# Zero fill on the GpSimd engine of the padded key and value buffers, both blocks

A Trainium2 kernel in raw Bass, reviewed for correctness before it was run.

## The reference

~~~python
import jax, jax.numpy as jnp
from jax import lax
import numpy as np
D_MODEL = 1024
BATCH = 1
SEQ = 256
DEPTH = 1
CHUNK = 64
PLE_DIM = 256
HEAD_DIM = 64
SWA_HEADS = 8
SWA_KV_HEADS = 2
SWA_GROUP = SWA_HEADS // SWA_KV_HEADS
WINDOW = 128
SWA_BLOCK = WINDOW
FOX_HEADS = 8
FOX_BLOCK = 128
D_FF = 4 * D_MODEL
N_BRANCH = 2
RMS_EPS = 1e-6
SWA_Q = SWA_HEADS * HEAD_DIM
SWA_KV = SWA_KV_HEADS * HEAD_DIM
FOX_W = FOX_HEADS * HEAD_DIM
GATE_W = N_BRANCH * D_MODEL
SPLIT_POINTS = tuple(np.cumsum([SWA_Q, SWA_KV, SWA_KV, FOX_W, FOX_W, FOX_W, FOX_HEADS]).tolist())
D_IN = SPLIT_POINTS[-1] + GATE_W
def alibi_slopes(n_heads):
    return jnp.asarray(np.array([2.0 ** (-8.0 * (h + 1) / n_heads) for h in range(n_heads)], dtype=np.float32))
def rms_norm(x, g):
    x32 = x.astype(jnp.float32)
    y = x32 * lax.rsqrt(jnp.mean(jnp.square(x32), axis=-1, keepdims=True) + RMS_EPS)
    return (y * g.astype(jnp.float32)).astype(x.dtype)
def sliding_window_attention(q, k, v, sinks):
    B, S = q.shape[0], q.shape[1]
    nb = S // SWA_BLOCK
    SB = SWA_BLOCK
    qb = q.reshape(B, nb, SB, SWA_KV_HEADS, SWA_GROUP, HEAD_DIM)
    kb = k.reshape(B, nb, SB, SWA_KV_HEADS, HEAD_DIM)
    vb = v.reshape(B, nb, SB, SWA_KV_HEADS, HEAD_DIM)
    def band(t):
        prev = jnp.pad(t[:, :-1], ((0, 0), (1, 0), (0, 0), (0, 0), (0, 0)))
        return jnp.concatenate([prev, t], axis=2)
    k_band, v_band = band(kb), band(vb)
    s = jnp.einsum('bnqkgd,bnskd->bnkgqs', qb, k_band).astype(jnp.float32) * (HEAD_DIM ** -0.5)
    qi = jnp.arange(SB)[:, None] + SB
    si = jnp.arange(2 * SB)[None, :]
    chunk_diff = qi // CHUNK - si // CHUNK
    band_ok = (chunk_diff >= 0) & (chunk_diff <= WINDOW // CHUNK)
    real_key = (jnp.arange(nb)[:, None, None] > 0) | (si >= SB)[None]
    mask = band_ok[None] & real_key
    slopes = alibi_slopes(SWA_HEADS).reshape(SWA_KV_HEADS, SWA_GROUP)
    alibi = -slopes[:, :, None, None] * jnp.abs(qi - si).astype(jnp.float32)
    s = jnp.where(mask[None, :, None, None], s + alibi[None, None], -jnp.inf)
    sink = jnp.broadcast_to(sinks.astype(jnp.float32).reshape(SWA_KV_HEADS, SWA_GROUP)[None, None, :, :, None, None],
                            s.shape[:-1] + (1,))
    probs = jax.nn.softmax(jnp.concatenate([s, sink], axis=-1), axis=-1)[..., :-1]
    out = jnp.einsum('bnkgqs,bnskd->bnqkgd', probs.astype(v.dtype), v_band)
    return out.reshape(B, S, SWA_Q)
def forgetting_attention(q, k, v, f_logit):
    B, S = q.shape[0], q.shape[1]
    nb = S // FOX_BLOCK
    log_f = jax.nn.log_sigmoid(f_logit.astype(jnp.float32))
    c = jnp.cumsum(log_f, axis=1)
    c_k = c.transpose(0, 2, 1)
    kh = k.transpose(0, 2, 1, 3)
    vh = v.transpose(0, 2, 1, 3)
    q_blocks = q.reshape(B, nb, FOX_BLOCK, FOX_HEADS, HEAD_DIM).transpose(1, 0, 3, 2, 4)
    c_blocks = c.reshape(B, nb, FOX_BLOCK, FOX_HEADS).transpose(1, 0, 3, 2)
    k_pos = jnp.arange(S)
    scale = HEAD_DIM ** -0.5
    def one_block(args):
        qb, cq, n = args
        s = jnp.einsum('bhqd,bhsd->bhqs', qb, kh).astype(jnp.float32) * scale
        s = s + cq[..., None] - c_k[:, :, None, :]
        q_pos = n * FOX_BLOCK + jnp.arange(FOX_BLOCK)
        s = jnp.where((k_pos[None, :] <= q_pos[:, None])[None, None], s, -jnp.inf)
        probs = jax.nn.softmax(s, axis=-1)
        return jnp.einsum('bhqs,bhsd->bhqd', probs.astype(vh.dtype), vh)
    out = lax.map(one_block, (q_blocks, c_blocks, jnp.arange(nb, dtype=jnp.int32)))
    return out.transpose(1, 0, 3, 2, 4).reshape(B, S, FOX_W)
def first_inputs(seed: int = 0) -> dict:
    key = jax.random.key(seed)
    ks = jax.random.split(key, 18)
    def dense(k, fan_in, fan_out):
        return jax.random.normal(k, (DEPTH, fan_in, fan_out), jnp.float32) * fan_in ** -0.5
    def gain(k, shape):
        return 1.0 + 0.02 * jax.random.normal(k, shape, jnp.float32)
    return {
        "x": jax.random.normal(ks[0], (BATCH, SEQ, D_MODEL), jnp.float32),
        "p": jax.random.normal(ks[1], (DEPTH, BATCH, SEQ, PLE_DIM), jnp.float32),
        "g_mix": gain(ks[2], (DEPTH, D_MODEL)),
        "w_in": dense(ks[3], D_MODEL, D_IN),
        "b_forget": 3.0 + 0.5 * jax.random.normal(ks[4], (DEPTH, FOX_HEADS), jnp.float32),
        "swa_sinks": 0.5 * jax.random.normal(ks[5], (DEPTH, SWA_HEADS), jnp.float32),
        "w_br_swa": dense(ks[6], SWA_Q, D_MODEL),
        "w_br_fox": dense(ks[7], FOX_W, D_MODEL),
        "w_mix_out": dense(ks[8], D_MODEL, D_MODEL),
        "g_mlp": gain(ks[9], (DEPTH, D_MODEL)),
        "w_ff1": dense(ks[10], D_MODEL, D_FF),
        "w_ff2": dense(ks[11], D_FF, D_MODEL),
        "g_ple": gain(ks[12], (DEPTH, D_MODEL)),
        "w_ple_gate": dense(ks[13], D_MODEL, D_MODEL),
        "w_ple_proj": dense(ks[14], PLE_DIM, D_MODEL),
        "g_final": gain(ks[15], (D_MODEL,)),
    }
def first_block(x, p, g_mix, w_in, b_forget, swa_sinks, w_br_swa, w_br_fox, w_mix_out,
              g_mlp, w_ff1, w_ff2, g_ple, w_ple_gate, w_ple_proj, g_final):
    B, S = x.shape[0], x.shape[1]
    h = x
    for i in range(DEPTH):
        u = rms_norm(h, g_mix[i])
        z = u @ w_in[i]
        q_a, k_a, v_a, q_b, k_b, v_b, f_b, gate_logits = jnp.split(z, SPLIT_POINTS, axis=-1)
        y_a = sliding_window_attention(
            q_a.reshape(B, S, SWA_HEADS, HEAD_DIM),
            k_a.reshape(B, S, SWA_KV_HEADS, HEAD_DIM),
            v_a.reshape(B, S, SWA_KV_HEADS, HEAD_DIM),
            swa_sinks[i]) @ w_br_swa[i]
        y_b = forgetting_attention(
            q_b.reshape(B, S, FOX_HEADS, HEAD_DIM),
            k_b.reshape(B, S, FOX_HEADS, HEAD_DIM),
            v_b.reshape(B, S, FOX_HEADS, HEAD_DIM),
            f_b + b_forget[i]) @ w_br_fox[i]
        gates = jax.nn.sigmoid(gate_logits).reshape(B, S, N_BRANCH, D_MODEL)
        mixed = gates[:, :, 0] * y_a + gates[:, :, 1] * y_b
        h = h + mixed @ w_mix_out[i]
        u = rms_norm(h, g_mlp[i])
        h = h + jnp.square(jax.nn.relu(u @ w_ff1[i])) @ w_ff2[i]
        ple_gate = jax.nn.sigmoid(rms_norm(h, g_ple[i]) @ w_ple_gate[i])
        h = h + ple_gate * (p[i] @ w_ple_proj[i])
    return rms_norm(h, g_final)
N_HEADS_A = 8
HEAD_DIM_A = 64
ROT_DIM = HEAD_DIM_A // 4
ROPE_THETA = 500000.0
N_HEADS_IDX = 8
HEAD_DIM_IDX = 64
TOPK_MAX = 256
Q_BLOCK = 128
N_HEADS_R = 4
HEAD_DIM_RK = 128
HEAD_DIM_RV = 256
RET_CHUNK = 128
RET_THETA = 10000.0
D_FF_2 = 2816
NORM_EPS = 1e-6
NEG = -1e30
SPLIT_SIZES = (
    N_HEADS_A * HEAD_DIM_A,
    N_HEADS_A * HEAD_DIM_A,
    N_HEADS_A * HEAD_DIM_A,
    N_HEADS_IDX * HEAD_DIM_IDX,
    HEAD_DIM_IDX,
    N_HEADS_IDX,
    N_HEADS_R * HEAD_DIM_RK,
    N_HEADS_R * HEAD_DIM_RK,
    N_HEADS_R * HEAD_DIM_RV,
    N_HEADS_R * HEAD_DIM_RV,
    D_MODEL,
    D_MODEL,
)
D_IN_2 = sum(SPLIT_SIZES)
def _rmsnorm(x, w):
    xf = x.astype(jnp.float32)
    y = xf * lax.rsqrt(jnp.mean(xf * xf, axis=-1, keepdims=True) + NORM_EPS)
    return (y * w.astype(jnp.float32)).astype(x.dtype)
def _rope_tables(seq_len, dim, theta):
    inv = 1.0 / (theta ** (jnp.arange(0, dim, 2, dtype=jnp.float32) / dim))
    ang = jnp.arange(seq_len, dtype=jnp.float32)[:, None] * inv[None, :]
    return jnp.cos(ang), jnp.sin(ang)
def _rotate(x, cos, sin):
    x1, x2 = jnp.split(x, 2, axis=-1)
    cs, sn = cos[:, None, :], sin[:, None, :]
    return jnp.concatenate([x1 * cs - x2 * sn, x1 * sn + x2 * cs], axis=-1).astype(x.dtype)
def _partial_rope(x, cos, sin):
    return jnp.concatenate([_rotate(x[..., :ROT_DIM], cos, sin), x[..., ROT_DIM:]], axis=-1)
def _dsa_attention(q, k, v, iq, ik, iw, topk):
    B, S, H, Dh = q.shape
    n_blk = S // Q_BLOCK
    kpos = jnp.arange(S)
    ikf = ik.astype(jnp.float32)
    idx_scale = HEAD_DIM_IDX ** -0.5
    w_scale = N_HEADS_IDX ** -0.5
    att_scale = Dh ** -0.5
    def block(i):
        start = i * Q_BLOCK
        qb = lax.dynamic_slice_in_dim(q, start, Q_BLOCK, axis=1)
        iqb = lax.dynamic_slice_in_dim(iq, start, Q_BLOCK, axis=1).astype(jnp.float32)
        iwb = lax.dynamic_slice_in_dim(iw, start, Q_BLOCK, axis=1).astype(jnp.float32)
        qpos = start + jnp.arange(Q_BLOCK)
        causal = kpos[None, :] <= qpos[:, None]
        s_h = jnp.einsum('bqhd,bsd->bqhs', iqb, ikf) * idx_scale
        score = jnp.einsum('bqh,bqhs->bqs', iwb * w_scale, jax.nn.relu(s_h))
        score = jnp.where(causal[None], score, NEG)
        _, idx = lax.top_k(score, topk)
        valid = idx <= qpos[None, :, None]
        kg = jax.vmap(lambda kb, ib: kb[ib])(k, idx)
        vg = jax.vmap(lambda vb, ib: vb[ib])(v, idx)
        logits = jnp.einsum('bqhd,bqkhd->bqhk', qb, kg).astype(jnp.float32) * att_scale
        logits = jnp.where(valid[:, :, None, :], logits, NEG)
        p = jax.nn.softmax(logits, axis=-1).astype(v.dtype)
        return jnp.einsum('bqhk,bqkhd->bqhd', p, vg)
    out = lax.map(block, jnp.arange(n_blk))
    return jnp.moveaxis(out, 0, 1).reshape(B, S, H, Dh)
def _retention(q, k, v):
    B, S, H, Dk = q.shape
    Dv = v.shape[-1]
    C = RET_CHUNK
    N = S // C
    log_g = jnp.log(1.0 - 2.0 ** (-5.0 - jnp.arange(H, dtype=jnp.float32)))
    qc = q.astype(jnp.float32).reshape(B, N, C, H, Dk)
    kc = k.astype(jnp.float32).reshape(B, N, C, H, Dk)
    vc = v.astype(jnp.float32).reshape(B, N, C, H, Dv)
    j = jnp.arange(C, dtype=jnp.float32)
    diff = j[:, None] - j[None, :]
    dmask = jnp.where(diff[None] >= 0,
                      jnp.exp(log_g[:, None, None] * jnp.maximum(diff, 0.0)[None]), 0.0)
    inner = jnp.einsum('bnihd,bnjhd->bnhij', qc, kc) * dmask[None, None]
    o_in = jnp.einsum('bnhij,bnjhe->bnihe', inner, vc)
    kdec = jnp.exp(log_g[:, None] * (C - 1.0 - j)[None, :])
    u = jnp.einsum('bnjhd,hj,bnjhe->bnhde', kc, kdec, vc)
    cdec = jnp.exp(log_g * C)[None, :, None, None]
    def step(r, u_n):
        return r * cdec + u_n, r
    _, r_prev = lax.scan(step, jnp.zeros((B, H, Dk, Dv), jnp.float32), jnp.moveaxis(u, 1, 0))
    r_prev = jnp.moveaxis(r_prev, 0, 1)
    qdec = jnp.exp(log_g[None, :] * (j + 1.0)[:, None])
    o_x = jnp.einsum('bnihd,bnhde->bnihe', qc, r_prev) * qdec[None, None, :, :, None]
    return (o_in + o_x).reshape(B, S, H, Dv).astype(v.dtype)
def _head_groupnorm(o, w):
    of = o.astype(jnp.float32)
    mu = jnp.mean(of, axis=-1, keepdims=True)
    var = jnp.mean(jnp.square(of - mu), axis=-1, keepdims=True)
    y = (of - mu) * lax.rsqrt(var + NORM_EPS)
    B, S, H, Dv = o.shape
    return (y.reshape(B, S, H * Dv) * w.astype(jnp.float32)).astype(o.dtype)
def second_inputs(seed: int = 0) -> dict:
    key = jax.random.key(seed)
    ks = jax.random.split(key, 16)
    f32 = jnp.float32
    D = D_MODEL
    def lin(k, fi, fo):
        return jax.random.normal(k, (fi, fo), f32) * fi ** -0.5
    def gain(k, n):
        return 1.0 + 0.02 * jax.random.normal(k, (n,), f32)
    return {
        "x": jax.random.normal(ks[0], (BATCH, SEQ, D), f32),
        "c": jax.random.normal(ks[1], (BATCH, D), f32),
        "w_ada": lin(ks[2], D, 6 * D) * 0.5,
        "b_ada": 0.01 * jax.random.normal(ks[3], (6 * D,), f32),
        "norm1_w": gain(ks[4], D),
        "w_in": lin(ks[5], D, D_IN_2),
        "w_attn_proj": lin(ks[6], N_HEADS_A * HEAD_DIM_A, D),
        "w_ret_proj": lin(ks[7], N_HEADS_R * HEAD_DIM_RV, D),
        "gn_w": gain(ks[8], N_HEADS_R * HEAD_DIM_RV),
        "w_out": lin(ks[9], D, D),
        "norm2_w": gain(ks[10], D),
        "w_ffn_gate": lin(ks[11], D, D_FF_2),
        "w_ffn_up": lin(ks[12], D, D_FF_2),
        "w_ffn_down": lin(ks[13], D_FF_2, D),
        "final_norm_w": gain(ks[14], D),
    }
def second_block(x, c, w_ada, b_ada, norm1_w, w_in, w_attn_proj, w_ret_proj, gn_w, w_out,
              norm2_w, w_ffn_gate, w_ffn_up, w_ffn_down, final_norm_w):
    B, S, D = x.shape
    topk = min(TOPK_MAX, S // 4)
    cos_a, sin_a = _rope_tables(S, ROT_DIM, ROPE_THETA)
    cos_r, sin_r = _rope_tables(S, HEAD_DIM_RK, RET_THETA)
    mod = jnp.dot(jax.nn.silu(c), w_ada) + b_ada
    shift1, scale1, gate1, shift2, scale2, gate2 = [m[:, None, :] for m in jnp.split(mod, 6, axis=-1)]
    for _ in range(DEPTH):
        h = _rmsnorm(x, norm1_w) * (1.0 + scale1) + shift1
        proj = jnp.dot(h, w_in)
        (qa, ka, va, iq, ik, iw, qr, kr, vr, gr, ga, gb) = jnp.split(
            proj, np.cumsum(SPLIT_SIZES)[:-1], axis=-1)
        qa = _partial_rope(qa.reshape(B, S, N_HEADS_A, HEAD_DIM_A), cos_a, sin_a)
        ka = _partial_rope(ka.reshape(B, S, N_HEADS_A, HEAD_DIM_A), cos_a, sin_a)
        va = va.reshape(B, S, N_HEADS_A, HEAD_DIM_A)
        iq = _partial_rope(iq.reshape(B, S, N_HEADS_IDX, HEAD_DIM_IDX), cos_a, sin_a)
        ik = _partial_rope(ik[:, :, None, :], cos_a, sin_a)[:, :, 0, :]
        att = _dsa_attention(qa, ka, va, iq, ik, iw, topk)
        y_a = jnp.dot(att.reshape(B, S, N_HEADS_A * HEAD_DIM_A), w_attn_proj)
        qr = _rotate(qr.reshape(B, S, N_HEADS_R, HEAD_DIM_RK), cos_r, sin_r)
        kr = _rotate(kr.reshape(B, S, N_HEADS_R, HEAD_DIM_RK), cos_r, sin_r) * (HEAD_DIM_RK ** -0.5)
        ret = _retention(qr, kr, vr.reshape(B, S, N_HEADS_R, HEAD_DIM_RV))
        y_r = jnp.dot(jax.nn.silu(gr) * _head_groupnorm(ret, gn_w), w_ret_proj)
        merged = jax.nn.sigmoid(ga) * y_a + jax.nn.sigmoid(gb) * y_r
        x = x + gate1 * jnp.dot(merged, w_out)
        h2 = _rmsnorm(x, norm2_w) * (1.0 + scale2) + shift2
        ffn = jnp.dot(jax.nn.silu(jnp.dot(h2, w_ffn_gate)) * jnp.dot(h2, w_ffn_up), w_ffn_down)
        x = x + gate2 * ffn
    return _rmsnorm(x, final_norm_w)
def setup_inputs(seed=0):
    out = dict(first_inputs(seed))
    for name, value in second_inputs(seed + 1).items():
        if name != "x":
            out[name + "_2"] = value
    return out
def reference(
    x, p, g_mix, w_in, b_forget, swa_sinks, w_br_swa, w_br_fox, w_mix_out, g_mlp, w_ff1, w_ff2,
    g_ple, w_ple_gate, w_ple_proj, g_final, c_2, w_ada_2, b_ada_2, norm1_w_2, w_in_2,
    w_attn_proj_2, w_ret_proj_2, gn_w_2, w_out_2, norm2_w_2, w_ffn_gate_2, w_ffn_up_2,
    w_ffn_down_2, final_norm_w_2,
):
    x = first_block(
        x, p, g_mix, w_in, b_forget, swa_sinks, w_br_swa, w_br_fox, w_mix_out, g_mlp, w_ff1,
        w_ff2, g_ple, w_ple_gate, w_ple_proj, g_final,
    )
    return second_block(
        x, c_2, w_ada_2, b_ada_2, norm1_w_2, w_in_2, w_attn_proj_2, w_ret_proj_2, gn_w_2,
        w_out_2, norm2_w_2, w_ffn_gate_2, w_ffn_up_2, w_ffn_down_2, final_norm_w_2,
    )
_drawn_inputs = setup_inputs
def setup_inputs(seed=0):
    import zlib
    import numpy as np
    out = dict(_drawn_inputs(seed))
    spreads = {}
    factors = {'g_mix': 6.805,
     'swa_sinks': 8.0,
     'g_mlp': 3.138,
     'g_ple': 132.809,
     'g_final': 2.716,
     'b_ada_2': 4.975,
     'norm1_w_2': 8.0,
     'gn_w_2': 8.0,
     'norm2_w_2': 8.0,
     'final_norm_w_2': 24.104}
    for name, (base, spread) in spreads.items():
        noise = np.random.default_rng([zlib.crc32(name.encode()), seed]).standard_normal(out[name].shape)
        drawn = base * np.exp(spread * noise) if base else spread * noise
        out[name] = __import__('jax').numpy.asarray(drawn.astype(out[name].dtype))
    for name, factor in factors.items():
        out[name] = (out[name] * factor).astype(out[name].dtype)
    return out
~~~

## The kernel before

This version failed with a data race:

~~~text
RaceCondition: Serialization hazard (Pool instruction with Q7 core 4 writing SBUF partitions 64-79 then Pool instruction with Q7 core 0 writing SBUF partitions 64-79): the earlier instruction is Pool instruction #8 and engine Pool is only synchronized with Pool instructions through #4 when the current instruction issues; two Q7 cores both reading, or both writing, the same 16 SBUF partitions at the same time can corrupt data and hang the Pool engine (seen on trn2 hardware). Make the Pool engine wait for the earlier instruction's completion before it issues the current one.
Earlier instruction:
I-599 :  PL Memset out=[dt.float32@small_set+58:[[768, 128], [1, 8]]] mode=Const constant=3204448256  update:S[neg_half]++1
Current instruction:
I-600 :  PL Memset out=[dt.float32@Z_set+1075712:[[16768, 64], [512, 2], [1, 256]]] mode=Const constant=0 
~~~

Parts that the change does not touch are left out, as marked.

~~~python
from contextlib import ExitStack
import numpy as np
import concourse.bass as bass
from concourse import mybir
P = 128
F32 = mybir.dt.float32
F32R = mybir.dt.float32r
BF16 = mybir.dt.bfloat16
ALU = mybir.AluOpType
ACT = mybir.ActivationFunctionType
AX = mybir.AxisListType
SEQ = 256
TILES = SEQ // P
D = 1024
KT = D // P
HD = 64
HEADS = 8
EPS = 1e-6
BIG = 1e30
LO_ROW = 64
TAKEN = -3e38
FAR = float(2.0 ** 100)
D_FF = 4096
D_FF_2 = 2816
R_HEADS = 4
R_DK = 128
R_DV = 256
TOPK = 64
KEYS = P + SEQ
TILE_KEYS = [(0, P), (P, KEYS)]
RAW = 8
SPLIT = 4
AHEAD = 3
FFN_RAW = 6
FFN_AHEAD = 2
SQUARE = [(half, kp) for k0 in (0, 2) for half in (0, 1) for kp in (k0, k0 + 1)]
V_GMIX, V_GMLP, V_GPLE, V_NORM1, V_NORM2, V_GN, V_BADA, V_C = 0, 8, 16, 24, 32, 40, 48, 96
V_ROWS = 104
C_IDENT = 0
C_SWA = 128
C_CAUSAL = C_SWA + KEYS
C_UPPER = C_CAUSAL + KEYS
C_COS_A = C_UPPER + P
C_SIN_A = C_COS_A + 16
C_COS_R = C_SIN_A + 16
C_SIN_R = C_COS_R + P
C_SLOPE = C_SIN_R + P
C_COLS = C_SLOPE + HEADS // 2
def constants():
# ... lines 50 to 52 left out
    for t, (k0, k1) in enumerate(TILE_KEYS):
# ... lines 54 to 57 left out
        c[:, C_CAUSAL + k0:C_CAUSAL + k1] = np.where(k <= a, 0.0, BIG)
    c[:, C_SLOPE:C_COLS] = 2.0 ** (2 * np.arange(HEADS // 2)[None, :] + 1 + q // HD)
    c[:, C_UPPER:C_UPPER + P] = q <= np.arange(P)[None, :]
    for dim, theta, c0, s0 in ((16, 500000.0, C_COS_A, C_SIN_A), (R_DK, 10000.0, C_COS_R, C_SIN_R)):
# ... lines 62 to 76 left out
SIGNALS = {
# ... lines 78 to 85 left out
    "lf_zero": "DVE: zeros under the forget logs", "tables": "DVE: float32r tables", "nsink": "DVE: minus the sinks",
    "neg_half": "Pool: exponent -1/2", "pads_zero": "Pool: zeros beside the heads' keys and values", "dve_chain": "DVE: results that its next instruction reads",
    "wt_done": "PE: banks transposed", "wt_hi": "ACT: their upper halves", "wt_lo": "DVE: their lower halves, the bank is free",
    "affine": "DVE: modulated contraction tiles", "affine_lo": "DVE: lower halves of modulated pairs",
# ... lines 90 to 98 left out
    "aT_hi": "ACT: pairs of heads, upper halves", "aT_lo": "DVE: pairs of heads, lower halves",
    "index_done": "PE: index heads' products", "index_relu": "ACT: their relu", "index_sum": "DVE: heads added", "selected": "DVE: mask of the selected keys",
    "kq_done": "PE: keys by queries", "decayed": "DVE: times the decay", "av_done": "PE: heads' outputs", "gvar": "DVE: variance + eps",
    "grstd": "Pool: rstd of the group norm", "gshift": "DVE: -mean * rstd", "og_done": "ACT: normed heads", "y_gated": "DVE: gated heads' tiles",
    "gr_done": "DVE: silu gates' tiles", "gn_half": "DVE: group norm's weight / 2",
# ... lines 104 to 131 left out
def build(nc, x, p, g_mix, w_in, b_forget, swa_sinks, w_br_swa, w_br_fox, w_mix_out, g_mlp, w_ff1, w_ff2,
# ... lines 133 to 146 left out
    U_BR = len(st.slot)
# ... lines 148 to 151 left out
    U_MO = len(st.slot)
    for half, kp in SQUARE:
        st.add([(0, 512, pair(w_mix_out[0], kp, 512 * half, 512))])
    U_FF = len(st.slot)
    for kp in range(4):
        st.add([(0, 512, pair(ff1, kp, 0, 512))])
    U_FFL = len(st.slot)
    FF_CHUNKS = D_FF // 512
# ... lines 160 to 164 left out
    U_FFE = len(st.slot)
    for kk in range(4):
        st.add([(0, 512, wide(ff2, 4 * (FF_CHUNKS - 1) + kk))])
    U_PP = len(st.slot)
    for kk in range(2):
        st.add([(0, 512, wide(w_ple_proj[0], kk))])
    U_PG = len(st.slot)
# ... lines 172 to 183 left out
    U_RP = len(st.slot)
# ... lines 185 to 187 left out
    U_WO = len(st.slot)
    for half, kp in SQUARE:
        st.add([(0, 512, pair(w_out_2, kp, 512 * half, 512))])
    U_FN = len(st.slot)
    FN_CHUNKS = D_FF_2 // 256
# ... lines 193 to 203 left out
    U_END = len(st.slot)
    U_FNL = U_FN + 4
    U_FNE = U_END - 2
# ... lines 207 to 209 left out
    with ExitStack() as ctx:
        def sb(name, shape, dt=F32):
            return ctx.enter_context(nc.sbuf_tensor(name, shape, dt))
        sems = {name: ctx.enter_context(nc.semaphore(name)) for name in SIGNALS}
# ... lines 214 to 223 left out
        nat = sb("nat", [P, 2, TILES, 512])
        junk = sb("junk", [P, 512], BF16)
        cst = sb("cst", [P, C_COLS])
        zero_r = sb("zero_r", [P, P], F32R)
        rstd_id = sb("rstd_id", [P, TILES, P])
        selected = sb("selected", [P, KEYS])
        one_row = sb("one_row", [P, 16], F32R)
        pick = sb("pick", [LO_ROW + HEADS, HEADS, P], F32R)
        cum = sb("cum", [LO_ROW + HEADS, SEQ], F32R)
        ones_r = sb("ones_r", [P, P], F32R)
        vrows = sb("vrows", [P, P])
        vec = sb("vec", [P, V_ROWS])
        small = sb("small", [P, 768])
        gate_b = sb("gate_b", [P, 2, D])
        Z = sb("Z", [P, 16768])
        ones = ones_r[:, :].bitcast(F32)
        ident = cst[:, C_IDENT:C_IDENT + P]
        causal = cst[:, C_CAUSAL:C_CAUSAL + KEYS]
        distance = cst[:, C_SWA:C_SWA + KEYS]
        upper = cst[:, C_UPPER:C_UPPER + P]
        at = [0]
        def sm(n):
            at[0] += n
            assert at[0] <= 768
            return small[:, at[0] - n:at[0]]
        rstd = sm(14).rearrange("p (k t) -> p k t", t=2)
        ms = sm(14).rearrange("p (k t) -> p k t", t=2)
        sq = sm(28).rearrange("p (k i t) -> p k i t", i=2, t=2)
        nr8 = sm(2)
        neg_half = sm(8).rearrange("p (k t) -> p k t", t=2)
        half_rstd = sm(4).rearrange("p (k t) -> p k t", t=2)
        sink = sm(8)
        nsink = sm(8)
        bf = sm(8)
        rmin = sm(48).rearrange("p (n t) -> p n t", t=2)
        psum_e = sm(48).rearrange("p (n t) -> p n t", t=2)
        rden = sm(48).rearrange("p (n t) -> p n t", t=2)
        esink = sm(16).rearrange("p (n t) -> p n t", t=2)
        fz = sm(16).rearrange("p (t n) -> p t n", t=2)
        fa = sm(16).rearrange("p (t n) -> p t n", t=2)
        lf = sm(2 * (LO_ROW + HEADS)).rearrange("p (t n) -> p t n", t=2)
        silu_c = sm(8)
        silu_now = sm(1)
        ctmp = sm(8)
        ada_col = sm(32)
        iw = sm(16).rearrange("p (t n) -> p t n", t=2)
        top8 = sm(16).rearrange("p (t n) -> p t n", t=2)
        gate_a1 = sm(8)
        gate_a2 = sm(8)
        bns = sm(48).rearrange("p (r t s) -> p r t s", r=4, t=2)
        mv = sm(16).rearrange("p (r t s) -> p r t s", r=4, t=2)
        gvar = sm(8).rearrange("p (r t) -> p r t", r=4)
        grstd = sm(8).rearrange("p (r t) -> p r t", r=4)
        gshift = sm(8).rearrange("p (r t) -> p r t", r=4)
        def z(c0, *dims):
            n = int(np.prod(dims))
            assert c0 + n <= Z.shape[1]
            v = Z[:, c0:c0 + n]
            if len(dims) == 2:
                v = v.rearrange("p (a b) -> p a b", a=dims[0])
            if len(dims) == 3:
                v = v.rearrange("p (a b c) -> p a b c", a=dims[0], b=dims[1])
            assert len(dims) <= 3
            return v
        prob = z(0, 2, KEYS)
        probT = z(768, 2, KEYS)
        qaT = z(1536, 4, SEQ)
        ka_pad = z(2560, 2, 2, SEQ)
        va_pad = z(3584, TILES, 5 * HD)
        qbT = z(4224, 4, SEQ)
        kb_pad = z(5248, 4, 2, SEQ)
        vb_pad = z(7296, TILES, 17 * HD)
        gates = z(9472, TILES, 2, D)
        ada_acc = z(0, 6 * D)
        ada_raw = z(6 * D, 4, 1536)
        p_sb = z(6 * D + 6144, TILES, SEQ)
        pg = z(8 * D, TILES, D)
        g_row = z(12800, D)
        pp0 = z(6 * D, 512)
        ada_rows = z(6 * D + 512, 512)[0:8, :]
        ada_hi, ada_lo = (v[:, :, :].rearrange("p k n -> p (k n)") for v in (xT_hi, xT_lo))
        ADA_PARTS = [((0, 0, 2 * D),), ((0, 3 * D, 2 * D),), ((0, 2 * D, D), (D, 5 * D, D))]
        iqT = z(1536, 4, SEQ)
        ik_pad = z(2560, 1, 2, SEQ)
        score = z(3072, KEYS)
        work = z(3456, KEYS)
        decay = z(1536, R_HEADS, KEYS)
        qsT = z(3840, 4, SEQ)
        ks_pad = z(4864, 4, 2, SEQ)
        vs_pad = z(6912, TILES, 17 * HD)
        qrT = z(9088, 4, SEQ)
        krT = z(10112, 4, SEQ)
        vr = z(11136, TILES, D)
        gr = z(13184, TILES, D)
        gates2 = {(0, 0): z(3840, TILES, 512), (0, 1): z(4864, TILES, 512), (1, 0): z(5888, TILES, 512), (1, 1): z(15232, TILES, 512)}
        temp = z(15232, 3, 512)
        grow2 = z(10752, D)
        ffn_gate = z(0, 2, 2 * 256)
        ffn_hid = z(1024, 2, 2 * 256)
        def values(pad):
            return pad[:, :, HD:].rearrange("p t (h d) -> p t h d", d=2 * HD)[:, :, :, 0:HD]
        B = ctx.enter_context(nc.psum_tensor("B", [P, 8, 512], F32))
        landed = [ctx.enter_context(nc.semaphore(f"landed{i}")) for i in range(RAW)]
        hi_done, lo_done, units_used = sem("hi_done"), sem("lo_done"), sem("units_used")
        block = ctx.enter_context(nc.Block())
        def spans(u):
            return max(d + n for d, n, _ in st.loads[u])
        @block.sync
        def _(sp):
            def load(u):
                prev = st.previous(u)
                if prev is not None:
                    sp.wait_ge(lo_done, prev + 1)
                for d, n, src in st.loads[u]:
                    sp.dma_start(raw[:, st.slot[u], :, d:d + n], src).then_inc(landed[st.slot[u]], 16)
            sp.dma_start(cst[:, C_IDENT:C_IDENT + P], consts[:, C_IDENT:C_IDENT + P]).then_inc(sem("ident_in"), 16)
            for half in range(2):
                for t in range(TILES):
                    sp.dma_start(h[:, t, 512 * half:512 * half + 512], x[0, t * P:(t + 1) * P, 512 * half:512 * half + 512]).then_inc(sem(f"x_in{half}"), 16)
            for u in range(4):
                load(u)
            sp.dma_start(cst[:, P:], consts[:, P:]).then_inc(sem("consts_in"), 16)
            for i, v in enumerate((g_mlp[0], g_ple[0], norm1_w_2, norm2_w_2, gn_w_2)):
                sp.dma_start(vrows[8 * i + 8:8 * i + 16, :], v.rearrange("(k p) -> k p", p=P)).then_inc(sem("vectors_in"), 16)
            sp.dma_start(vrows[V_BADA:V_BADA + 48, :], b_ada_2.rearrange("(k p) -> k p", p=P)).then_inc(sem("vectors_in"), 16)
            sp.dma_start(vrows[V_C:V_C + 8, :], c_2[0].rearrange("(k p) -> k p", p=P)).then_inc(sem("vectors_in"), 16)
            for u in range(4, U_FFL):
                load(u)
            with sp.Fori(1, FF_CHUNKS) as j:
                for r in range(8):
                    sp.wait_ge(lo_done, j * 8 + (U_FFL + r - RAW - 7))
                    if r < 4:
                        src = ff1.rearrange("(k p) n -> p k n", p=P)[:, 2 * r:2 * r + 2, bass.ds(j * 512, 512)]
                    else:
                        src = ff2.rearrange("(k p) (h n) -> p k h n", p=P, n=512)[:, bass.ds(j * 4 + (r - 8), 1), :, :].rearrange("p k h n -> p (k h) n")
                    sp.dma_start(raw[:, st.slot[U_FFL + r], :, :], src).then_inc(landed[st.slot[U_FFL + r]], 16)
            for u in range(U_FFE, U_FNL):
                load(u)
            with sp.Fori(0, (FN_CHUNKS - 1) // 2) as i:
                for q in range(12):
                    u = U_FNL + q
                    j0, e = 1 + q // 6, q % 6
                    sp.wait_ge(lo_done, i * 12 + (u - FFN_RAW + 1))
                    if e < 4:
                        for d, w in ((0, w_ffn_gate_2), (256, w_ffn_up_2)):
                            src = w.rearrange("(k p) n -> p k n", p=P)[:, 2 * e:2 * e + 2, bass.ds(i * 512 + 256 * j0, 256)]
                            sp.dma_start(raw[:, st.slot[u], :, d:d + 256], src).then_inc(landed[st.slot[u]], 16)
                    else:
                        src = w_ffn_down_2.rearrange("(k p) (h n) -> p k h n", p=P, n=512)[
                            :, bass.ds(i * 4 + (2 * (j0 - 1) + e - 4), 1), :, :].rearrange("p k h n -> p (k h) n")
                        sp.dma_start(raw[:, st.slot[u], :, :], src).then_inc(landed[st.slot[u]], 16)
            for u in range(U_FNE, U_END):
                load(u)
            for t in range(TILES):
                for half in range(2):
                    sp.wait_ge(sem("y_ready"), TILES + 2 * t + half + 1)
                    sp.dma_start(out[0, t * P:(t + 1) * P, 512 * half:512 * half + 512],
                                 h[:, t, 512 * half:512 * half + 512]).then_inc(sem("stored"), 16)
            sp.wait_ge(sem("stored"), 64)
        @block.gpsimd
        def _(pool):
            pool.dma_start(vrows[0:8, :], g_mix[0].rearrange("(k p) -> k p", p=P)).then_inc(sem("g_mix_in"), 16)
            pool.dma_start(sink, swa_sinks.partition_broadcast(P).rearrange("p a n -> p (a n)")).then_inc(sem("sinks_in"), 16)
            pool.dma_start(bf, b_forget.partition_broadcast(P).rearrange("p a n -> p (a n)")).then_inc(sem("forget_in"), 16)
            roots = [0]
            def root(k, n=1, t0=0, t1=TILES):
                roots[0] += 1
                pool.wait_ge(sem("ms_done"), roots[0])
                nc.gpsimd.tensor_tensor(rstd[:, k:k + n, t0:t1], ms[:, k:k + n, t0:t1], neg_half[:, :, t0:t1][:, 0:n], ALU.pow)\
                    .then_inc(sem("rstd_done"), 1)
            def zero_halves(keys):
                nc.gpsimd.memset(keys[HD:, :, 0, :], 0.0)
                nc.gpsimd.memset(keys[0:HD, :, 1, :], 0.0).then_inc(sem("pads_zero"), 1)
            def zero_gaps(pad):
                nc.gpsimd.memset(pad[:, :, :], 0.0).then_inc(sem("pads_zero"), 1)
            nc.gpsimd.memset(neg_half, -0.5).then_inc(sem("neg_half"), 1)
            zero_halves(ka_pad)
            zero_gaps(va_pad)
            zero_halves(kb_pad)
            zero_gaps(vb_pad)
            pool.wait_ge(sem("neg_half"), 1)
            root(0)
            pool.dma_start(g_row, g_final[None, :].partition_broadcast(P).rearrange("p a n -> p (a n)")).then_inc(sem("g_row_in"), 16)
            for i, v in enumerate((2, 5)):
                pool.dma_start(gate_b[0:1, i, :], b_ada_2[None, v * D:(v + 1) * D]).then_inc(sem("gate_bias_in"), 16)
            pool.wait_ge(sem("mixed_done"), 4)
            pool.dma_start(p_sb, p[0, 0].rearrange("(t p) n -> p t n", p=P)).then_inc(sem("p_in"), 16)
            wa = w_ada_2.rearrange("(k p) n -> p k n", p=P)
            for q in range(4):
                pool.dma_start(ada_raw[:, q, :], wa[:, 0, 1536 * q:1536 * (q + 1)]).then_inc(sem(f"ada_in{q}"), 16)
            root(1)
            with pool.Fori(1, KT) as kt:
                for q in range(4):
                    pool.wait_ge(sem("ada_used"), kt * 4 + (q - 3))
                    pool.dma_start(ada_raw[:, q, :], wa[:, bass.ds(kt, 1), 1536 * q:1536 * (q + 1)].rearrange("p k n -> p (k n)")).then_inc(sem(f"ada_in{q}"), 16)
            pool.wait_ge(sem("ada_used"), 4 * KT)
            pool.wait_ge(sem("gate_bias_in"), 32)
            for i, v in enumerate((2, 5)):
                part = ada_acc[0:1, v * D:(v + 1) * D]
                nc.gpsimd.tensor_tensor(part, part, gate_b[0:1, i, :], ALU.add).then_inc(sem("gate_bias_added"), 1)
            root(2)
            pool.wait_ge(sem("ada_rows_out"), 1)
            pool.dma_start(vrows[0:32, :], ada_rows.rearrange("r (k n) -> r k n", n=P)).then_inc(sem("ada_rows_in"), 16)
            root(3, 2)
            pool.wait_ge(sem("y_ready"), TILES)
            zero_halves(ik_pad)
            zero_halves(ks_pad)
            zero_gaps(vs_pad)
            pool.wait_ge(sem("selected"), 1)
            pool.dma_start(decay.rearrange("p r n -> p (r n)"), decay_dram).then_inc(sem("decay_in"), 16)
            for i in range(R_HEADS):
                pool.wait_ge(sem("gvar"), i + 1)
                nc.gpsimd.tensor_tensor(grstd[:, i, :], gvar[:, i, :], neg_half[:, 0, :], ALU.pow).then_inc(sem("grstd"), 1)
            pool.wait_ge(sem("mixed_done"), 8)
            pool.dma_start(grow2, final_norm_w_2[None, :].partition_broadcast(P).rearrange("p a n -> p (a n)")).then_inc(sem("grow2_in"), 16)
            root(5)
            for t in range(TILES):
                root(6, 1, t, t + 1)
        @block.scalar
        def _(act):
            done = [0]
            def split_hi(u, n, landed_at, used_at):
                act.wait_ge(landed[st.slot[u]], landed_at)
                if used_at is not None:
                    act.wait_ge(units_used, used_at)
                nc.scalar.activation(w_hi[:, u % SPLIT, :, 0:n], raw[:, st.slot[u], :, 0:n], ACT.Copy).then_inc(hi_done, 1)
            def split_to(u_last):
                for u in range(done[0], u_last + 1):
                    split_hi(u, spans(u), st.landed[u], u - SPLIT + 1 if u >= SPLIT else None)
                done[0] = max(done[0], u_last + 1)
            wt = [0]
            def wide_hi(banks, dst, kt0, scale=None, bias=None):
                for i, b in enumerate(banks):
                    act.wait_ge(sem("wt_done"), wt[0] + 1)
                    for kk in range(2):
                        kt = kt0 + 2 * i + kk
                        src = B[:, b, kk * SEQ:(kk + 1) * SEQ]
                        if scale is None:
                            if kk == 0:
                                last = nc.scalar.activation(dst[:, kt:kt + 2, :], B[:, b, :].rearrange("p (k n) -> p k n", k=2), ACT.Copy)
                        elif bias is None:
                            last = nc.scalar.activation(dst[:, kt, :], src, ACT.Copy, scale=vec[:, scale + kt:scale + kt + 1])
                        else:
                            last = nc.scalar.activation(dst[:, kt, :], src, ACT.Identity, scale=scale[:, kt:kt + 1], bias=bias[:, kt:kt + 1])
                    last.then_inc(sem("wt_hi"), 1)
                    wt[0] += 1
            squared_so_far = [0]
            def squares(k, half, ready, count, src=None, tiles=range(TILES)):
                src = h if src is None else src
                for t in tiles:
                    if ready is not None:
                        act.wait_ge(ready, count + t)
                    if squared_so_far[0]:
                        act.wait_ge(sem("squares"), squared_so_far[0])
                    nc.scalar.activation(junk[:, :], src[:, t, 512 * half:512 * half + 512], ACT.Square, scale=D ** -0.5,
                                         accum_out=sq[:, k, half, t:t + 1]).then_inc(sem("squares"), 1)
                    squared_so_far[0] += 1
            def head_exp(n, swa):
                act.wait_ge(sem("rmin_done"), n + 1)
                for t, (k0, k1) in enumerate(TILE_KEYS):
                    last = nc.scalar.activation(prob[:, n % 2, k0:k1], prob[:, n % 2, k0:k1], ACT.Exp, scale=-1.0,
                                                bias=rmin[:, n, t:t + 1], accum_out=psum_e[:, n, t:t + 1])
                if swa:
                    last = nc.scalar.activation(esink[:, n, :], rmin[:, n, :], ACT.Exp, bias=sink[:, n:n + 1])
                last.then_inc(sem("exp_done"), 1)
            def head_pt(n):
                act.wait_ge(sem("pt_done"), n + 1)
                if n >= 2:
                    act.wait_ge(sem("pv_done"), n - 1)
                nc.scalar.activation(probT[:, n % 2, :], B[:, 6, 0:KEYS], ACT.Copy).then_inc(sem("pt_copied"), 1)
            def head_out_hi(m, kt):
                act.wait_ge(sem("pv_done"), 2 * m + 2)
                nc.scalar.activation(sT_hi[:, kt, :], B[:, 7, (m % 2) * SEQ:(m % 2 + 1) * SEQ], ACT.Copy).then_inc(sem("aT_hi"), 1)
            def to_nat(k, t, src, scale, dst=None):
                return nc.scalar.activation(nat[:, k % 2, t, 0:512] if dst is None else dst, src, ACT.Copy, scale=scale)
            act.wait_ge(sem("vec_T"), 1)
            nc.scalar.activation(vec[:, 0:8], B[:, 7, 0:8], ACT.Copy).then_inc(sem("vec_done"), 1)
            act.wait_ge(sem("vec_done"), 1)
            wide_hi((0, 1), xT_hi, 0, V_GMIX)
            split_to(0)
            wide_hi((2, 3), xT_hi, 4, V_GMIX)
            split_to(3)
            for half in range(2):
                squares(0, half, None, 0)
            act.wait_ge(sem("nr8_done"), 1)
            split_to(AHEAD + 3)
            act.wait_ge(sem("vec_T"), 2)
            nc.scalar.activation(vec[:, 8:], B[:, 7, 8:V_ROWS], ACT.Copy).then_inc(sem("vec_done"), 1)
            act.wait_ge(units_used, 4)
            for t in range(TILES):
                r = rstd[:, 0, t:t + 1]
                for dup in range(2):
                    to_nat(0, t, B[:, t, 0:P].rearrange("p (g d) -> p g d", g=2), r,
                           nat[:, 0, t, 0:2 * P].rearrange("p (g u d) -> p g u d", g=2, u=2)[:, :, dup, :])
                if t == 0:
                    act.wait_ge(sem("pads_zero"), 2)
                to_nat(0, t, B[:, t, P:2 * P].rearrange("p (h d) -> p h d", d=HD), r, values(va_pad)[:, t, :, :])
                last = to_nat(0, t, B[:, t, 2 * P:2 * P + 8], r, fz[:, t, :])
            last.then_inc(sem("evac"), 1)
            for c in range(1, 5):
                split_to(4 * c + 3 + AHEAD)
                act.wait_ge(units_used, 4 * c + 4)
                if 2 <= c < 4:
                    act.wait_ge(sem("natT_bank"), 2 * c - 3)
                for t in range(TILES):
                    bank = B[:, 2 * (c % 2) + t, :]
                    r = rstd[:, 0, t:t + 1]
                    if c == 4:
                        act.wait_ge(sem("pads_zero"), 4)
                        last = to_nat(c, t, bank.rearrange("p (h d) -> p h d", d=HD), r, values(vb_pad)[:, t, :, :])
                    else:
                        last = to_nat(c, t, bank, nr8[:, t:t + 1] if c < 3 else r)
                last.then_inc(sem("evac"), 1)
                if c == 1:
                    act.wait_ge(sem("f_logit"), 1)
                    nc.scalar.activation(fa, fz, ACT.Abs).then_inc(sem("f_act"), 1)
                    act.wait_ge(sem("f_act"), 1)
                    nc.scalar.activation(fa, fa, ACT.Exp, scale=-1.0).then_inc(sem("f_act"), 1)
                    act.wait_ge(sem("f_act"), 2)
                    nc.scalar.activation(fa, fa, ACT.Ln, bias=1.0).then_inc(sem("f_act"), 1)
                if c == 3:
                    act.wait_ge(sem("cum_done"), 1)
                    nc.scalar.activation(cum[:, :], B[0:LO_ROW + HEADS, 7, 0:SEQ], ACT.Copy).then_inc(sem("cum_hi"), 1)
            for n in range(2 * HEADS + 4):
                u = 20 + n
                split_to(u + AHEAD)
                if n < 16 and n % 4 == 3:
                    c = 5 + n // 4
                    act.wait_ge(units_used, u + 1)
                    for t in range(TILES):
                        g = n // 4
                        last = nc.scalar.activation(gates[:, t, g // 2, 512 * (g % 2):512 * (g % 2) + 512], B[:, 2 * (c % 2) + t, :],
                                                    ACT.Tanh, scale=half_rstd[:, 0, t:t + 1])
                    last.then_inc(sem("evac"), 1)
                if n < 16:
                    head_exp(n, n < HEADS)
                if 0 <= n - 2 < 16:
                    head_pt(n - 2)
                if 4 <= n < 20 and n % 2 == 0:
                    head_out_hi(n // 2 - 2, n // 2 - 2)
            split_to(U_MO + 1)
            wide_hi((2, 3), xT_hi, 0)
            split_to(U_MO + 1 + AHEAD)
            wide_hi((0, 1), xT_hi, 4)
            split_to(U_MO + 6 + AHEAD)
            wide_hi((2, 3), sT_hi, 0, V_GMLP)
            split_to(U_MO + 7 + AHEAD)
            nc.scalar.activation(ctmp, vec[:, V_C:V_C + 8], ACT.Tanh, scale=0.5).then_inc(sem("c_tanh"), 1)
            split_to(U_FF + AHEAD)
            wide_hi((4, 5), sT_hi, 4, V_GMLP)
            for half in range(2):
                squares(1, half, sem("h_done"), 2 * half + 1)
            split_to(U_FF + 1 + AHEAD)
            def relu2(j_done):
                for t in range(TILES):
                    nc.scalar.activation(nat[:, 0, t, :], B[:, t, :], ACT.Relu, scale=rstd[:, 1, t:t + 1]).then_inc(sem("relu"), 1)
                act.wait_ge(sem("relu"), j_done)
                for t in range(TILES):
                    nc.scalar.activation(nat[:, 1, t, :], nat[:, 0, t, :], ACT.Square).then_inc(sem("squared"), 1)
            def hidden_hi(banks=(0, 1)):
                for i in banks:
                    b = 2 + i
                    nc.scalar.activation(xT_hi[:, 2 * i:2 * i + 2, :], B[:, b, :].rearrange("p (k n) -> p k n", k=2),
                                         ACT.Copy).then_inc(sem("hid_hi"), 1)
            split_to(U_FF + 3 + AHEAD)
            act.wait_ge(sem("rstd_done"), 2)
            act.wait_ge(units_used, U_FF + 4)
            relu2(2)
            act.wait_ge(sem("hid_T"), 2)
            hidden_hi()
            with act.Fori(1, FF_CHUNKS) as j:
                def loop_split(r):
                    u = U_FFL + r
                    act.wait_ge(landed[st.slot[u]], j * 16 + (st.landed[u] - 16))
                    act.wait_ge(units_used, j * 8 + (u - SPLIT - 7))
                    nc.scalar.activation(w_hi[:, u % SPLIT, :, :], raw[:, st.slot[u], :, :], ACT.Copy).then_inc(hi_done, 1)
                for r in range(AHEAD, 7):
                    loop_split(r)
# ... lines 602 to 671 left out
            for q in range(60):
# ... lines 673 to 675 left out
                if q % 4 == 3:
# ... lines 677 to 679 left out
                    for t in range(TILES):
                        bank = B[:, 2 * (c % 2) + t, :]
                        if c == 1:
                            for dup in range(2):
                                to_nat(1, t, bank[:, 0:HD], 1.0, nat[:, 1, t, dup * HD:(dup + 1) * HD])
                            last = to_nat(1, t, bank[:, HD:HD + 8], HEADS ** -0.5, iw[:, t, :])
                        elif c in (0, 2, 3, 5, 6):
                            last = to_nat((0, 1, 0, 1, 0, 0, 1)[c], t, bank, {0: HD ** -0.5, 2: -HD ** -0.5}.get(c, 1.0))
                        elif c == 4:
                            act.wait_ge(sem("pads_zero"), 7)
                            last = to_nat(0, t, bank.rearrange("p (h d) -> p h d", d=HD), 1.0, values(vs_pad)[:, t, :, :])
                        elif c in (7, 8):
                            last = to_nat(0, t, bank, 1.0, vr[:, t, 512 * (c - 7):512 * (c - 6)])
# ... lines 693 to 766 left out
        def _(dve):
# ... lines 768 to 813 left out
            def copy_T_halves(k, dst, banks, n, zeros):
                dve.wait_ge(sem("pads_zero"), zeros)
                for i, b in enumerate(banks):
                    dve.wait_ge(sem("natT_bank"), natb[0] + 1)
                    for e, rows in enumerate((slice(0, HD), slice(HD, P))):
                        last = nc.vector.tensor_copy(dst[rows, 2 * i:2 * i + n, e, :], B[rows, b, 0:n * SEQ].rearrange("p (k n) -> p k n", k=n))
                    natb[0] += 1
# ... lines 821 to 854 left out
            nc.vector.tensor_scalar(half_rstd[:, 0, :], rstd[:, 0, :], 0.5, None, ALU.mult).then_inc(sem("half_done"), 1)
            nc.vector.tensor_scalar(nr8, rstd[:, 0, :], -HD ** -0.5, None, ALU.mult).then_inc(sem("nr8_done"), 1)
            split_to(AHEAD + 2)
            dve.wait_ge(sem("consts_in"), 16)
# ... lines 859 to 872 left out
            split_to(7 + AHEAD)
            copy_T_halves(0, ka_pad, (4,), 2, 1)
            dve.wait_ge(sem("f_act"), 3)
            dve.wait_ge(sem("lf_zero"), 1)
            for row in (0, LO_ROW):
                nc.vector.scalar_tensor_tensor(lf[:, :, row:row + HEADS], fz, 0.0, fa, ALU.min, ALU.subtract).then_inc(sem("log_f"), 1)
            for k in (1, 2, 3):
# ... lines 880 to 884 left out
                else:
                    copy_T_halves(3, kb_pad, (4, 5), 2, 3)
                if k == 2:
                    dve.wait_ge(sem("cum_hi"), 1)
# ... lines 889 to 1069 left out
            def rope(k, heads):
                v = nat[:, k % 2, :, 0:heads * HD].rearrange("p t (h d) -> p t h d", d=HD)
                tab = [cst[:, c:c + 16].rearrange("p (t d) -> p t d", t=2)[:, :, None, :].to_broadcast([P, 2, heads, 8]) for c in (C_COS_A, C_SIN_A)]
                rotate(v[:, :, :, 0:8], v[:, :, :, 8:16], *tab, (2, heads, 8))
# ... lines 1074 to 1077 left out
            TOP_ROUNDS = (21, 22, 23, 25, 26, 27, 29, 30)
            ROPE = {4: (4, HEADS), 8: (5, 2), 12: (6, HEADS), 16: (7, HEADS)}
            COPY = {8: (4, iqT, (6, 7), 2), 16: (6, qsT, (6, 7), 2), 28: (8, qrT, (6, 7), 2), 32: (9, krT, (6, 7), 2)}
            COPY_HALVES = {12: (5, ik_pad, (6,), 1, 5), 20: (7, ks_pad, (6, 7), 2, 6)}
# ... lines 1082 to 1262 left out
        def _(pe):
# ... lines 1264 to 1298 left out
            def head_pt(n):
# ... lines 1300 to 1304 left out
                m.then_inc(sem("pt_done"), 1)
            def head_pv(n, pad, hv):
                pe.wait_ge(sem("pt_copied"), n + 1)
                m_, odd = n // 2, n % 2
                if not odd and m_ >= 1:
                    pe.wait_ge(sem("aT_lo"), m_)
                c0 = 2 * HD * hv + (0 if odd else HD)
                f0 = (m_ % 2) * SEQ
                nc.tensor.matmul(B[:, 7, f0:f0 + SEQ], pad[:, 0, c0:c0 + P], probT[:, odd, 0:SEQ], start=not odd, stop=False)
                nc.tensor.matmul(B[:, 7, f0 + P:f0 + SEQ], pad[:, 1, c0:c0 + P], probT[:, odd, SEQ:KEYS],
                                 start=False, stop=bool(odd)).then_inc(sem("pv_done"), 1)
            pe.wait_ge(sem("ident_in"), 16)
# ... lines 1317 to 1354 left out
            for n in range(2 * HEADS + 4):
# ... lines 1356 to 1372 left out
                if n < 16:
# ... lines 1374 to 1380 left out
                    qT = qaT if swa else qbT
                    keys = ka_pad[:, n // 4, n % 2, :] if swa else kb_pad[:, pair_, n % 2, :]
                    for t, (k0, k1) in enumerate(TILE_KEYS):
                        s = B[:, 4 + n % 2, k0:k1]
                        m = nc.tensor.matmul(s, qT[:, pair_, t * P:(t + 1) * P], keys[:, 0:k1 - k0], start=True, stop=swa)
                        if not swa:
                            m = nc.tensor.matmul(s, pick[:, n - HEADS, :], cum[:, 0:k1 - k0], start=False, stop=True)
# ... lines 1388 to 1390 left out
                if 0 <= n - 3 < 16:
                    k = n - 3
                    if k < HEADS:
                        head_pv(k, va_pad, k // 4)
                    else:
                        head_pv(k, vb_pad, k - HEADS)
            pe.wait_ge(sem("aT_lo"), 8)
            for i in range(4):
# ... lines 1399 to 1507 left out
            NAT_T = {7: (4, (6, 7), 2), 11: (5, (6,), 1), 15: (6, (6, 7), 2), 19: (7, (6, 7), 2), 27: (8, (6, 7), 2), 31: (9, (6, 7), 2)}
            for q in range(60):
# ... lines 1510 to 1526 left out
                if 13 <= q < 21:
# ... lines 1528 to 1532 left out
                    for t, (k0, k1) in enumerate(TILE_KEYS):
                        m = nc.tensor.matmul(B[:, 4 + i % 2, k0:k1], iqT[:, i // 2, t * P:(t + 1) * P],
                                             ik_pad[:, 0, i % 2, 0:k1 - k0], start=True, stop=True)
                    m.then_inc(sem("index_done"), 1)
                if 33 <= q < 41:
# ... lines 1538 to 1543 left out
                    for t, (k0, k1) in enumerate(TILE_KEYS):
                        m = nc.tensor.matmul(B[:, 4 + n % 2, k0:k1], qsT[:, (n % HEADS) // 2, t * P:(t + 1) * P],
                                             ks_pad[:, (n % HEADS) // 2, n % 2, 0:k1 - k0], start=True, stop=True)
                    m.then_inc(sem("scores_done"), 1)
                if 35 <= q < 43:
# ... lines 1549 to 1551 left out
                if 36 <= q < 44:
                    head_pv(q - 20, vs_pad, q - 36)
                if q >= 44 and (q - 44) % 3 == 0 and (q - 44) // 3 < R_HEADS:
                    i = (q - 44) // 3
# ... lines 1556 to 1646 left out
_INS = ["x", "p", "g_mix", "w_in", "b_forget", "swa_sinks", "w_br_swa", "w_br_fox", "w_mix_out", "g_mlp", "w_ff1", "w_ff2",
        "g_ple", "w_ple_gate", "w_ple_proj", "g_final", "c_2", "w_ada_2", "b_ada_2", "norm1_w_2", "w_in_2", "w_attn_proj_2",
        "w_ret_proj_2", "gn_w_2", "w_out_2", "norm2_w_2", "w_ffn_gate_2", "w_ffn_up_2", "w_ffn_down_2", "final_norm_w_2"]
def kernel(**inputs):
# ... lines 1651 to 1654 left out
    def give(name, a):
        arrays[f"in_{name}_dram"] = a
        args.append(nc.dram_tensor(f"in_{name}_dram", a.shape, F32, kind="ExternalInput").ap())
# ... lines 1658 to 1662 left out
    args.append(nc.dram_tensor("out_0_dram", (1, SEQ, D), F32, kind="ExternalOutput").ap())
# ... lines 1664 to 1666 left out
~~~

## The change

The attention heads use key and value buffers with zeros beside each head's data, so that two heads of 64 can share a 128-row contraction or a 128-column output. The GpSimd engine clears these buffers before the Vector and Scalar engines fill in the heads' parts. The change clears each key buffer with one memset over all 128 partitions, in place of two memsets on partition halves. Every GpSimd core therefore stays on its own 16 partitions, and each buffer still raises `pads_zero` once.

~~~diff
--- before.py
+++ after.py
@@ -390,18 +390,15 @@
                 roots[0] += 1
                 pool.wait_ge(sem("ms_done"), roots[0])
                 nc.gpsimd.tensor_tensor(rstd[:, k:k + n, t0:t1], ms[:, k:k + n, t0:t1], neg_half[:, :, t0:t1][:, 0:n], ALU.pow)\
                     .then_inc(sem("rstd_done"), 1)
-            def zero_halves(keys):
-                nc.gpsimd.memset(keys[HD:, :, 0, :], 0.0)
-                nc.gpsimd.memset(keys[0:HD, :, 1, :], 0.0).then_inc(sem("pads_zero"), 1)
-            def zero_gaps(pad):
-                nc.gpsimd.memset(pad[:, :, :], 0.0).then_inc(sem("pads_zero"), 1)
+            def zero(pad):
+                nc.gpsimd.memset(pad, 0.0).then_inc(sem("pads_zero"), 1)
             nc.gpsimd.memset(neg_half, -0.5).then_inc(sem("neg_half"), 1)
-            zero_halves(ka_pad)
-            zero_gaps(va_pad)
-            zero_halves(kb_pad)
-            zero_gaps(vb_pad)
+            zero(ka_pad[:, :, :, :])
+            zero(va_pad[:, :, :])
+            zero(kb_pad[:, :, :, :])
+            zero(vb_pad[:, :, :])
             pool.wait_ge(sem("neg_half"), 1)
             root(0)
             pool.dma_start(g_row, g_final[None, :].partition_broadcast(P).rearrange("p a n -> p (a n)")).then_inc(sem("g_row_in"), 16)
             for i, v in enumerate((2, 5)):
@@ -425,11 +422,11 @@
             pool.wait_ge(sem("ada_rows_out"), 1)
             pool.dma_start(vrows[0:32, :], ada_rows.rearrange("r (k n) -> r k n", n=P)).then_inc(sem("ada_rows_in"), 16)
             root(3, 2)
             pool.wait_ge(sem("y_ready"), TILES)
-            zero_halves(ik_pad)
-            zero_halves(ks_pad)
-            zero_gaps(vs_pad)
+            zero(ik_pad[:, :, :, :])
+            zero(ks_pad[:, :, :, :])
+            zero(vs_pad[:, :, :])
             pool.wait_ge(sem("selected"), 1)
             pool.dma_start(decay.rearrange("p r n -> p (r n)"), decay_dram).then_inc(sem("decay_in"), 16)
             for i in range(R_HEADS):
                 pool.wait_ge(sem("gvar"), i + 1)
~~~

## The check

The check is the build for the chip, then a run in the instruction-level simulator with its race detector on. The run must end, and the outputs must be finite and agree with the reference within bounds. The ways it can end:

A. it passes
B. a data race: two accesses to the same memory (SBUF, PSUM or DRAM) that nothing orders, a PSUM bank conflict among them
C. a semaphore race: a wait that different increments can meet, or an increment or clear that is not ordered with a wait and can change what the wait sees
D. deadlock or hang: instructions wait on each other for ever, whether the build finds the cycle, the simulator stops, or the run times out
E. NaN or inf turns up in an output or on the way
F. wrong values: finite, but they differ from the reference by more than the check allows
G. a read of memory that was never written or still holds another tile's data, or an access out of bounds
H. the build refuses the kernel: no space, an operand or instruction that the hardware rules do not allow, or a check of the builder such as low-precision accumulation
I. the chip stops the program with an error

## The review, before the run

**The reported hazard.** The old `keys[HD:, :, 0, :]` started at partition 64, so by the tool's message core 0 wrote partitions 64-79 while core 4 could still be in the `neg_half` memset there. After the change every Pool compute instruction in view starts at partition 0:
- The seven `zero(...)` calls, the `neg_half` memset, `root` and the `grstd` powers cover 128 partitions, so each core keeps its own slice.
- The gate-bias adds use `ada_acc[0:1, ...]` and `gate_b[0:1, ...]`, which is core 0 on its own partitions.

The Trainium skill's GPSIMD Engine Reference gives core k partitions 16k to 16k+15, and that now holds throughout. No pair of Pool instructions reaches the same 16 partitions from two cores. The one early value that Pool reads back, `neg_half`, still has `pool.wait_ge(sem("neg_half"), 1)` before `root(0)`.

**Semaphore counts.** Each old helper incremented `pads_zero` once, and `zero` does too. The order is ka 1, va 2, kb 3, vb 4, ik 5, ks 6, vs 7. The waits match:
- DVE waits 1 and 3 in the first block, then 5 and 6 through `COPY_HALVES`.
- ACT waits 2, 4 and 7.

All increments come from one in-order engine, and none sits in a loop.

**Newly overwritten bytes, first block.** The memset now also clears the halves that hold real keys, so a late memset would erase data. `copy_T_halves` does `dve.wait_ge(sem("pads_zero"), zeros)` before any write, and that increment belongs to the memset of the same buffer. ka is Z 2560-3584, va 3584-4224, kb 5248-7296 and vb 7296-9472. These are disjoint from each other, from `qaT` (1536-2560), from `qbT` (4224-5248) and from `gates` (from 9472). The value pads were already cleared in full.

**Newly overwritten bytes, second block.** ik is 2560-3072, ks 4864-6912 and vs 6912-9088. They reuse, among other views, `ada_acc` (0-6144), `pp0` (6144-6656) and `ada_rows` (6656-7168, rows 0-7).
- The guard is `pool.wait_ge(sem("y_ready"), TILES)`, unchanged.
- The new bytes are rows 0-63 of slot 0 and rows 64-127 of slot 1.
- `ada_rows` meets ks only in pair 3, slot 1 (6656-6912). Its rows 0-7 there were cleared by the old code as well, so the change adds no overlap with that DMA's source.
- `ada_acc` was already overwritten in the complementary halves, so the ordering requirement is the same.
- The later `decay` load over ik waits for `selected`, after the index products are consumed.

**Shapes and build.** The key views are `[128, a, 2, 256]` and the value views `[128, 2, 320]` or `[128, 2, 1088]`. The slices have matching rank, and all are fp32 in SBUF. The highest pad column is 9472 of 16768.

**Deadlock.** The first four memsets wait on nothing. The last three wait only on `y_ready`, which needs none of them. Work per buffer is about the same: ka was two fills of 512 columns and is now one of 1024.

**Numerics and uninitialised reads.** The final contents are the same as intended before: zeros, then heads copied over them. `head_pv` slices `c0 = 2 * HD * hv + (0 if odd else HD)`, which pairs a head with a cleared gap. The full clear leaves no part of a pad unwritten.

**Least trusted place.** This is the second-block clear behind `y_ready`. The DMA that reads `ada_rows` signals `ada_rows_in`, and Pool does not wait on it directly. Safety needs the `y_ready` chain to include the PE transpose of those rows, which is in code left out. The earlier run stopped at the start of the Pool stream, so it gives no evidence about this or anything later. The change does not make it worse, and the rest of the visible synchronisation is consistent.

Chances: A 64, B 16, C 4, D 4, E 2, F 5, G 2, H 2, I 1.

Forecast: A

## The result

The version failed with a data race.

~~~text
RaceCondition: Single-core race (core 0)
WRITE(Z) without proper synchronization with prior op WRITE(Z) that updates g_row_in to 16, but this WRITE only waited on g_row_in >= 0. The prior op is SDMA packets on SWDGE queue 0 (qPoolDynamic) engines 0,1,2,3,4,5,6,7,8,9,10,11,12,13,14,15 (#3 on engine 0).
Prior Instruction I-607 :  PL DMACopy out=[dt.float32@Z_set+12800:[[16768, 128], [1, 1024]]] in=[dt.float32@in_g_final_dram_set:[[0, 128], [1, 1024]]] queue=qPoolDynamic mode=Copy oob_is_err=True cce_op=AluOpType.bypass single_packet=False ant_dge_precooked=False  update:S[g_row_in]+=16
Current Instruction I-933 : ACT Activation out=[dt.float32@Z_set+12544:[[16768, 128], [1, 512]]] in=[dt.float32@B_set+1536:[[4096, 128], [1, 512]], 0, dt.float32@small_set+67:[[768, 128], [1, 1]], 0] func=ActivationFunctionType.Tanh  update:S[evac]++1
~~~

## The repair

A later version passed the same check. Against the failing version:

~~~diff
--- before.py
+++ after.py
@@ -394,23 +394,23 @@
             def zero(pad):
                 nc.gpsimd.memset(pad, 0.0).then_inc(sem("pads_zero"), 1)
             nc.gpsimd.memset(neg_half, -0.5).then_inc(sem("neg_half"), 1)
             zero(ka_pad[:, :, :, :])
             zero(va_pad[:, :, :])
             zero(kb_pad[:, :, :, :])
             zero(vb_pad[:, :, :])
             pool.wait_ge(sem("neg_half"), 1)
             root(0)
-            pool.dma_start(g_row, g_final[None, :].partition_broadcast(P).rearrange("p a n -> p (a n)")).then_inc(sem("g_row_in"), 16)
             for i, v in enumerate((2, 5)):
                 pool.dma_start(gate_b[0:1, i, :], b_ada_2[None, v * D:(v + 1) * D]).then_inc(sem("gate_bias_in"), 16)
             pool.wait_ge(sem("mixed_done"), 4)
             pool.dma_start(p_sb, p[0, 0].rearrange("(t p) n -> p t n", p=P)).then_inc(sem("p_in"), 16)
+            pool.dma_start(g_row, g_final[None, :].partition_broadcast(P).rearrange("p a n -> p (a n)")).then_inc(sem("g_row_in"), 16)
             wa = w_ada_2.rearrange("(k p) n -> p k n", p=P)
             for q in range(4):
                 pool.dma_start(ada_raw[:, q, :], wa[:, 0, 1536 * q:1536 * (q + 1)]).then_inc(sem(f"ada_in{q}"), 16)
             root(1)
             with pool.Fori(1, KT) as kt:
                 for q in range(4):
                     pool.wait_ge(sem("ada_used"), kt * 4 + (q - 3))
                     pool.dma_start(ada_raw[:, q, :], wa[:, bass.ds(kt, 1), 1536 * q:1536 * (q + 1)].rearrange("p k n -> p (k n)")).then_inc(sem(f"ada_in{q}"), 16)
             pool.wait_ge(sem("ada_used"), 4 * KT)
~~~

## Which parts matter

Each of these was run through the same check:

- only the part of the repair at lines 403 to 403 (from `pool.dma_start(g_row, g_final[None, :].partition_broadcast(P).rearrang`) of the failing version: deadlocked ("DeadlockException: Deadlock detected! / simulate(): machine quiescent with 7 timeline(s) still parked — deadlock: /   core 0 I-1229: parked on SemWait { wait: SyncWait { sync_type: semaphore, id: 198, ant_name: Some("ada_rows"), wait_mode: sem_ge_imm, wait_value: Some(1), wait_reg: None }, receive_overhead_ns: 8 }")
- only the part of the repair at lines 408 to 408 (from `wa = w_ada_2.rearrange("(k p) n -> p k n", p=P)`) of the failing version: failed with a data race, as before

## Why

The fault is an overlap in the scratch tensor `Z` between a row loaded early and a buffer filled later. It is not in the memsets that the change rewrote.

`gates = z(9472, TILES, 2, D)` holds 4096 columns, 9472 to 13568. `g_row = z(12800, D)` holds columns 12800 to 13824. They share columns 12800 to 13568, which is 768 of the row's 1024.

Pool issues `pool.dma_start(g_row, g_final[None, :]...)` right after `root(0)`, ahead of `pool.wait_ge(sem("mixed_done"), 4)`. The Scalar engine later writes `gates` with Tanh in the loop `for n in range(2 * HEADS + 4)`, when `n % 4 == 3`. No wait on `g_row_in` comes before that write, so the tool reports "only waited on g_row_in >= 0".

The numbers in the message single out one write:
- The output starts at 12544. Since 12544 - 9472 = 3072 = 2048 + 1024, this is t = 1 with g = 2, so n = 11 and c = 7.
- The bank is 2 * (7 % 2) + 1 = 3, and 3 * 512 = 1536, as printed for `B`.
- The scale sits at `small` column 67. That is `half_rstd` for t = 1, because `half_rstd` starts at 14 + 14 + 28 + 2 + 8 = 66.

This write covers 12544 to 13056 and meets the row in 12800 to 13056. It is the first gate write to do so: t = 0 ends at 11520, and t = 1 with g = 0 or 1 ends at 12544. The write for g = 3, t = 1 would lie wholly inside the row.

The `g_row` load appears as an unchanged line in the diff, so the version before had it too. That run stopped earlier, at the memsets. Clearing that hazard let this run reach the overlap.

The repair moves the load below `pool.wait_ge(sem("mixed_done"), 4)`, next to the load of `p_sb`. `p_sb` lies at 12288 to 12800, also inside `gates`, and was already behind that wait.

The part runs separate the two halves of the move:
- Adding the late load while keeping the early one gave the same kind of failure, a data race. The early load is the cause.
- Deleting the early load alone gave no race report but a deadlock. No printed line then raises `g_row_in`, so a consumer waiting on it could not go on. That wait is not in the printed lines, and the message names a wait on `ada_rows`, so the chain between the two is not shown.

Both halves are needed: the deletion removes the race and the late load supplies the row. This is a cure. A wait on `g_row_in` before the gates would have satisfied the ordering, but the gates would then have overwritten most of the row (not run).

The lines that raise `mixed_done` are left out. That its fourth increment follows the last read of `gates` is supported by the passing run, not by code shown.

## On a chip

Yes, it would do harm: if the load lands first, the tanh values replace 768 columns of the `g_final` row before its use, and if it lands after the gate writes but before they are read, the row replaces gate values. This rests on the addresses in the code and on the Trainium skill's DMA page, which says that only the full completion count shows that the data has landed; the line that reads `g_row` is not printed.

## The review in hindsight

The review cleared the reported hazard and the `pads_zero` counts correctly. It also noted that the earlier run "gives no evidence about this or anything later".

It then closed with "the rest of the visible synchronisation is consistent" without checking the DMAs that follow the first block's memsets. In its overlap list it wrote "`gates` (from 9472)" with no end column, and compared `gates` only with the pads that the change touched. The end is 9472 + 2 * 2 * 1024 = 13568, and `g_row = z(12800, D)` starts below it.

The `g_row` load stands in the diff's own context, above `pool.wait_ge(sem("mixed_done"), 4)`, while the `p_sb` load below that wait shows what guards this region. All these lines were printed. Following the Pool stream past `root(0)` and giving each write a column range would have shown the overlap with `gates`. The letter B got only 16.

## What to carry to other kernels

When a fix clears a failure near the start of an instruction stream, everything after that point may still be untested, so review the unchanged lines that follow as if they were new. For views carved by hand from one tensor, write down start and end columns for every view, and for each early load ask which view is live there between the load and its use. If a live buffer is written in that gap, ordering the two writes is not enough: hold the load, for example by a wait, until after the buffer's last use, or move one of the two to other space. When neighbouring loads into the same region wait on a semaphore and one does not, check that one first.
